# Vector-engine ordering of the slot-table offset removal, expert counts and first gathered-token copy in the MoE routing stage

A Trainium2 kernel in raw Bass, reviewed for correctness before it was run.

## The reference

~~~python
import math
import jax, jax.numpy as jnp
from jax import lax
import numpy as np
D_MODEL = 1024
BATCH = 1
SEQ = 256
DEPTH = 1
N_META = 16
S5_GROUP = 16
S5_GROUPS = 32
S5_WIDTH = S5_GROUP * S5_GROUPS
S5_STATE = 64
DT_MIN = 0.001
DT_MAX = 0.1
HG_HEADS = 4
HG_HEAD_DIM = 128
HG_WIDTH = HG_HEADS * HG_HEAD_DIM
CHUNK = 64
N_BRANCH = 2
IN_WIDTH = S5_WIDTH + 4 * HG_WIDTH + N_BRANCH * D_MODEL
IN_SPLITS = (S5_WIDTH, S5_WIDTH + HG_WIDTH, S5_WIDTH + 2 * HG_WIDTH,
             S5_WIDTH + 3 * HG_WIDTH, S5_WIDTH + 4 * HG_WIDTH)
N_EXPERTS = 32
TOP_K = 4
D_EXPERT = D_MODEL
SWIGLU_ALPHA = 1.702
SWIGLU_LIMIT = 7.0
MOE_BLOCK = 256
EPS = 1e-6
kernel_name = "hybrid_s5_hgrn2_moe_meta"
def rmsnorm(x, gain):
    x32 = x.astype(jnp.float32)
    y = x32 * lax.rsqrt(jnp.mean(x32 * x32, axis=-1, keepdims=True) + EPS)
    return (y * gain.astype(jnp.float32)).astype(x.dtype)
def s5_mixer(u, lam_re, lam_im, log_dt, b_re, b_im, c_re, c_im, d_skip, w_glu):
    f32 = jnp.float32
    bsz, seq_len, _ = u.shape
    u32 = u.astype(f32).reshape(bsz, seq_len, S5_GROUPS, S5_GROUP)
    lam = lax.complex(lam_re.astype(f32), lam_im.astype(f32))
    dt = jnp.exp(log_dt.astype(f32))[:, None]
    lam_bar = jnp.exp(lam * dt)
    b_mat = lax.complex(b_re.astype(f32), b_im.astype(f32))
    b_bar = ((lam_bar - 1.0) / lam)[:, :, None] * b_mat
    bu = jnp.einsum('gph,blgh->blgp', b_bar, u32.astype(jnp.complex64))
    a = jnp.broadcast_to(lam_bar, bu.shape)
    def combine(left, right):
        a_l, b_l = left
        a_r, b_r = right
        return a_r * a_l, a_r * b_l + b_r
    _, states = lax.associative_scan(combine, (a, bu), axis=1)
    c_mat = lax.complex(c_re.astype(f32), c_im.astype(f32))
    y = jnp.real(jnp.einsum('ghp,blgp->blgh', c_mat, states)) + d_skip.astype(f32) * u32
    y = jax.nn.gelu(y.reshape(bsz, seq_len, S5_WIDTH))
    return y * jax.nn.sigmoid(y @ w_glu.astype(f32))
def hgrn2_mixer(q, fpre, v, g, lb, gn_gain):
    f32 = jnp.float32
    bsz, seq_len, _ = q.shape
    f = lb + (1.0 - lb) * jax.nn.sigmoid(fpre.astype(f32))
    logf = jnp.log(f)
    k = 1.0 - f
    q = jax.nn.silu(q.astype(f32))
    v = v.astype(f32)
    pad = CHUNK - N_META
    def to_chunks(t):
        t = jnp.pad(t, ((0, 0), (pad, 0), (0, 0)))
        n_chunks = t.shape[1] // CHUNK
        t = t.reshape(bsz, n_chunks, CHUNK, HG_HEADS, HG_HEAD_DIM)
        return t.transpose(1, 0, 3, 2, 4)
    qc, kc, vc, lc = to_chunks(q), to_chunks(k), to_chunks(v), to_chunks(logf)
    bc = jnp.cumsum(lc, axis=3)
    causal = jnp.tril(jnp.ones((CHUNK, CHUNK), dtype=bool))[:, :, None]
    def step(state, inp):
        qi, ki, vi, bi = inp
        diff = bi[:, :, :, None, :] - bi[:, :, None, :, :]
        decay = jnp.exp(jnp.where(causal, diff, -jnp.inf))
        scores = jnp.einsum('bhid,bhjd,bhijd->bhij', qi, ki, decay)
        o = scores @ vi + jnp.einsum('bhid,bhde->bhie', qi * jnp.exp(bi), state)
        b_last = bi[:, :, -1:, :]
        state = (jnp.exp(b_last[:, :, 0, :, None]) * state
                 + jnp.einsum('bhjd,bhje->bhde', ki * jnp.exp(b_last - bi), vi))
        return state, o
    s0 = jnp.zeros((bsz, HG_HEADS, HG_HEAD_DIM, HG_HEAD_DIM), f32)
    _, o = lax.scan(step, s0, (qc, kc, vc, bc))
    o = o.transpose(1, 0, 3, 2, 4).reshape(bsz, -1, HG_HEADS, HG_HEAD_DIM)[:, pad:]
    o = o * lax.rsqrt(jnp.mean(o * o, axis=-1, keepdims=True) + EPS)
    o = o.reshape(bsz, seq_len, HG_WIDTH) * gn_gain.astype(f32)
    return o * jax.nn.silu(g.astype(f32))
def moe(xn, w_router, b_router, w_gate_up, b_gate_up, w_down, b_down):
    f32 = jnp.float32
    bsz, seq_len, d = xn.shape
    tokens = xn.reshape(-1, d)
    n_tok = tokens.shape[0]
    logits = (tokens @ w_router + b_router).astype(f32)
    top_logits, top_idx = lax.top_k(logits, TOP_K)
    top_w = jax.nn.softmax(top_logits, axis=-1)
    n_assign = n_tok * TOP_K
    flat_e = top_idx.reshape(-1).astype(jnp.int32)
    flat_tok = jnp.repeat(jnp.arange(n_tok, dtype=jnp.int32), TOP_K)
    flat_w = top_w.reshape(-1)
    order = jnp.argsort(flat_e)
    sorted_e = flat_e[order]
    counts = jnp.bincount(flat_e, length=N_EXPERTS).astype(jnp.int32)
    padded = (counts + MOE_BLOCK - 1) // MOE_BLOCK * MOE_BLOCK
    padded_end = jnp.cumsum(padded)
    padded_start = padded_end - padded
    start = jnp.cumsum(counts) - counts
    rank = jnp.arange(n_assign, dtype=jnp.int32) - start[sorted_e]
    dest = padded_start[sorted_e] + rank
    n_blocks = -(-n_assign // MOE_BLOCK) + N_EXPERTS
    n_rows = n_blocks * MOE_BLOCK
    row_tok = jnp.full((n_rows,), n_tok, dtype=jnp.int32).at[dest].set(flat_tok[order])
    row_w = jnp.zeros((n_rows,), f32).at[dest].set(flat_w[order])
    block_start = jnp.arange(n_blocks, dtype=jnp.int32) * MOE_BLOCK
    block_e = jnp.minimum(jnp.searchsorted(padded_end, block_start, side='right'), N_EXPERTS - 1)
    tokens_pad = jnp.concatenate([tokens, jnp.zeros((1, d), tokens.dtype)], axis=0)
    x_rows = tokens_pad[row_tok].reshape(n_blocks, MOE_BLOCK, d)
    def expert_block(args):
        xb, e = args
        gu = xb @ w_gate_up[e] + b_gate_up[e]
        gate = jnp.minimum(gu[:, ::2], SWIGLU_LIMIT)
        up = jnp.clip(gu[:, 1::2], -SWIGLU_LIMIT, SWIGLU_LIMIT)
        glu = gate * jax.nn.sigmoid(gate * SWIGLU_ALPHA)
        return ((up + 1.0) * glu) @ w_down[e] + b_down[e]
    y_rows = lax.map(expert_block, (x_rows, block_e)).reshape(n_rows, d)
    y = jax.ops.segment_sum(y_rows * row_w[:, None].astype(y_rows.dtype), row_tok,
                            num_segments=n_tok + 1)[:n_tok]
    return y.reshape(bsz, seq_len, d).astype(xn.dtype)
def setup_inputs(seed: int = 0) -> dict:
    key = jax.random.key(seed)
    ks = jax.random.split(key, 32)
    f32 = jnp.float32
    nrm = lambda k, shape, scale: jax.random.normal(k, shape, f32) * scale
    L_ = DEPTH
    x = jax.random.normal(ks[0], (BATCH, SEQ, D_MODEL), f32)
    meta_tokens = nrm(ks[1], (N_META, D_MODEL), 1.0)
    norm1_gain = 1.0 + nrm(ks[2], (L_, D_MODEL), 0.02)
    w_in = nrm(ks[3], (L_, D_MODEL, IN_WIDTH), D_MODEL ** -0.5)
    s5_lambda_re = -0.5 * jnp.exp(nrm(ks[4], (L_, S5_GROUPS, S5_STATE), 0.01))
    s5_lambda_im = (jnp.pi * jnp.arange(S5_STATE, dtype=f32))[None, None, :] + nrm(ks[5], (L_, S5_GROUPS, S5_STATE), 0.01)
    s5_log_dt = jax.random.uniform(ks[6], (L_, S5_GROUPS), f32, math.log(DT_MIN), math.log(DT_MAX))
    s5_b_re = nrm(ks[7], (L_, S5_GROUPS, S5_STATE, S5_GROUP), (2 * S5_GROUP) ** -0.5)
    s5_b_im = nrm(ks[8], (L_, S5_GROUPS, S5_STATE, S5_GROUP), (2 * S5_GROUP) ** -0.5)
    s5_c_re = nrm(ks[9], (L_, S5_GROUPS, S5_GROUP, S5_STATE), (2 * S5_STATE) ** -0.5)
    s5_c_im = nrm(ks[10], (L_, S5_GROUPS, S5_GROUP, S5_STATE), (2 * S5_STATE) ** -0.5)
    s5_d = nrm(ks[11], (L_, S5_GROUPS, S5_GROUP), 1.0)
    s5_w_glu = nrm(ks[12], (L_, S5_WIDTH, S5_WIDTH), S5_WIDTH ** -0.5)
    hgrn_lb_logits = nrm(ks[13], (L_ + 1, HG_WIDTH), 0.1)
    hgrn_norm_gain = 1.0 + nrm(ks[14], (L_, HG_WIDTH), 0.02)
    w_branch_s5 = nrm(ks[15], (L_, S5_WIDTH, D_MODEL), S5_WIDTH ** -0.5)
    w_branch_hgrn = nrm(ks[16], (L_, HG_WIDTH, D_MODEL), HG_WIDTH ** -0.5)
    w_out = nrm(ks[17], (L_, D_MODEL, D_MODEL), D_MODEL ** -0.5)
    norm2_gain = 1.0 + nrm(ks[18], (L_, D_MODEL), 0.02)
    w_router = nrm(ks[19], (L_, D_MODEL, N_EXPERTS), D_MODEL ** -0.5)
    b_router = nrm(ks[20], (L_, N_EXPERTS), 0.01)
    w_gate_up = nrm(ks[21], (L_, N_EXPERTS, D_MODEL, 2 * D_EXPERT), D_MODEL ** -0.5)
    b_gate_up = nrm(ks[22], (L_, N_EXPERTS, 2 * D_EXPERT), 0.01)
    w_down = nrm(ks[23], (L_, N_EXPERTS, D_EXPERT, D_MODEL), D_EXPERT ** -0.5)
    b_down = nrm(ks[24], (L_, N_EXPERTS, D_MODEL), 0.01)
    final_norm_gain = 1.0 + nrm(ks[25], (D_MODEL,), 0.02)
    return {"x": x, "meta_tokens": meta_tokens, "norm1_gain": norm1_gain, "w_in": w_in,
            "s5_lambda_re": s5_lambda_re, "s5_lambda_im": s5_lambda_im, "s5_log_dt": s5_log_dt,
            "s5_b_re": s5_b_re, "s5_b_im": s5_b_im, "s5_c_re": s5_c_re, "s5_c_im": s5_c_im,
            "s5_d": s5_d, "s5_w_glu": s5_w_glu, "hgrn_lb_logits": hgrn_lb_logits,
            "hgrn_norm_gain": hgrn_norm_gain, "w_branch_s5": w_branch_s5, "w_branch_hgrn": w_branch_hgrn,
            "w_out": w_out, "norm2_gain": norm2_gain, "w_router": w_router, "b_router": b_router,
            "w_gate_up": w_gate_up, "b_gate_up": b_gate_up, "w_down": w_down, "b_down": b_down,
            "final_norm_gain": final_norm_gain}
def reference(x, meta_tokens, norm1_gain, w_in, s5_lambda_re, s5_lambda_im, s5_log_dt,
              s5_b_re, s5_b_im, s5_c_re, s5_c_im, s5_d, s5_w_glu, hgrn_lb_logits,
              hgrn_norm_gain, w_branch_s5, w_branch_hgrn, w_out, norm2_gain, w_router, b_router,
              w_gate_up, b_gate_up, w_down, b_down, final_norm_gain):
    f32 = jnp.float32
    bsz = x.shape[0]
    meta = jnp.broadcast_to(meta_tokens[None].astype(x.dtype), (bsz, N_META, D_MODEL))
    h = jnp.concatenate([meta, x], axis=1)
    lower_bounds = jnp.cumsum(jax.nn.softmax(hgrn_lb_logits.astype(f32), axis=0), axis=0)
    for l in range(DEPTH):
        xn = rmsnorm(h, norm1_gain[l])
        proj = xn @ w_in[l]
        u, q, fpre, v, og, gates = jnp.split(proj, IN_SPLITS, axis=-1)
        y_s5 = s5_mixer(u, s5_lambda_re[l], s5_lambda_im[l], s5_log_dt[l], s5_b_re[l], s5_b_im[l],
                        s5_c_re[l], s5_c_im[l], s5_d[l], s5_w_glu[l])
        y_hg = hgrn2_mixer(q, fpre, v, og, lower_bounds[l], hgrn_norm_gain[l])
        gate_s5, gate_hg = jnp.split(jax.nn.sigmoid(gates.astype(f32)), N_BRANCH, axis=-1)
        merged = (gate_s5 * (y_s5 @ w_branch_s5[l].astype(f32))
                  + gate_hg * (y_hg @ w_branch_hgrn[l].astype(f32)))
        h = h + merged.astype(h.dtype) @ w_out[l]
        h = h + moe(rmsnorm(h, norm2_gain[l]), w_router[l], b_router[l], w_gate_up[l],
                    b_gate_up[l], w_down[l], b_down[l])
    y = rmsnorm(h, final_norm_gain)[:, N_META:]
    return y
_drawn_inputs = setup_inputs
def setup_inputs(seed=0):
    import zlib
    import numpy as np
    out = dict(_drawn_inputs(seed))
    spreads = {}
    factors = {'s5_lambda_re': 200.0,
     'hgrn_lb_logits': 3.065,
     'hgrn_norm_gain': 2.841,
     'b_gate_up': 8.0,
     'b_down': 8.0,
     'final_norm_gain': 21.922,
     's5_lambda_im': 27.776,
     's5_log_dt': 31.496,
     's5_b_re': 34.928,
     's5_b_im': 52.752,
     's5_c_re': 27.056,
     's5_c_im': 25.032}
    for name, (base, spread) in spreads.items():
        noise = np.random.default_rng([zlib.crc32(name.encode()), seed]).standard_normal(out[name].shape)
        drawn = base * np.exp(spread * noise) if base else spread * noise
        out[name] = __import__('jax').numpy.asarray(drawn.astype(out[name].dtype))
    for name, factor in factors.items():
        out[name] = (out[name] * factor).astype(out[name].dtype)
    return out
~~~

## The kernel before

This version failed with a data race:

~~~text
RaceCondition: Single-core race (core 0)
WRITE(rout) without proper synchronization with prior op READ(rout) which is DVE instruction #438, but this WRITE is only synchronized with DVE instructions through #436.
Prior Instruction I-4329 : DVE TensorScalarPtr out=[dt.float32@cst_set+512:[[1095, 128], [1, 64]]] in=[dt.float32@cst_set+1008:[[1095, 128], [1, 64]], 4096, dt.float32@rout_set+1152:[[1400, 128], [1, 1]]] op0=AluOpType.add reverse0=False op1=AluOpType.is_equal reverse1=False apply_transpose=False is_tensor_scalar_addr=False is_scalar_tensor_tensor=False is_tensor_tensor_scan=False negate_second_output=False  update:S[first_picks]++1
Current Instruction I-4330 : DVE TensorScalarPtr out=[dt.float32@rout_set+1152:[[1400, 128], [1, 32]]] in=[dt.float32@rout_set+1152:[[1400, 128], [1, 32]], -4096] op0=AluOpType.add reverse0=False op1=AluOpType.bypass reverse1=False apply_transpose=False is_tensor_scalar_addr=False is_scalar_tensor_tensor=False is_tensor_tensor_scan=False negate_second_output=False 
~~~

Parts that the change does not touch are left out, as marked.

~~~python
from contextlib import ExitStack
import numpy as np
import concourse.bass as bass
from concourse import mybir
F32 = mybir.dt.float32
I32 = mybir.dt.int32
U32 = mybir.dt.uint32
ALU = mybir.AluOpType
ACT = mybir.ActivationFunctionType
AX = mybir.AxisListType.X
P = 128
META, SEQ = 16, 256
TOK = META + SEQ
D = 1024
KD = D // P
W5 = 512
KW = W5 // P
HEADS = 4
STATES = 32 * 64
ST = STATES // P
TT = SEQ // P
E = 32
TOPK = 4
SLOTS = 64
EXTRA = 20
ITEMS = E + EXTRA
UP, DOWN = 4, 2
PIECES = UP + DOWN
PC = 4096
PLACES = 10
HEAD, ROUND = 2, 5
HOME = [4, 5, 2, 3, 8, 9, 6, 7, 0, 1]
RING = 8
EPS = 1e-6
LIMIT = 7.0
LEVELS = [64, 32, 16, 8, 4, 2, 1]
MAGIC = 1.5 * 2.0 ** 23
TWO_PI = 6.2831850
GELU_C = 2 * 0.7978845608028654
C_ID, C_TRI, C_MASK = 0, P, 2 * P
C_T = C_MASK + len(LEVELS) * 64
C_IE = C_T + TOK
C_IS = C_IE + E
C_GC = C_IS + SLOTS
C_GB = C_GC + 4
C_PI = C_GB + 2
C_SEL = C_PI + 1
C_ALL = C_SEL + META
# ... lines 49 to 68 left out
def build(nc, a, out):
    with ExitStack() as ctx:
        def sb(name, shape, dt=F32):
            return ctx.enter_context(nc.sbuf_tensor(name, shape, dt))
        def sem(name):
            return ctx.enter_context(nc.semaphore(name))
# ... lines 75 to 99 left out
        BEYOND = 6144
# ... lines 101 to 127 left out
        NT = TOK
# ... lines 129 to 183 left out
        lgq = at(mixed, 4864, TT, P)
        xgS = at(mixed, 5120, 512)
        brt = mixed[:, 5120:5120 + E]
        ysl = at(mixed, 5632, 512)
# ... lines 188 to 193 left out
        ps = [ctx.enter_context(nc.psum_tensor(f"ps{i}", [P, 512], F32)) for i in range(8)]
# ... lines 195 to 210 left out
        iwt = at(rout, 1264, TT, ITEMS + 2)
        slot, wt = ([table[:, t, 0:E] for t in range(TT)] for table in (islot, iwt))
        s = {}
        for n in """consts xload0 xload1 meta rows ident_in gain1_in gain1_turned gain1_ready s5rows bload cload glu_w branch5_w branchh_w out_w expert_rows
# ... lines 215 to 224 left out
                    rank_mm slot_ready tr_mm cnt_ready start_mm oh_ready item_mm idx_ready
                    rms_out pcol_in inv_m xm_ready ohb_used mixed sum_turned sumT_ready wrt_ready inv_ready count_ready og_used first_picks
                    pick_ready gathered xg_ready gate_in gate_sg h_done
                    ct_mm ct_ready ysl_ready comb0 comb1 added1 piece_used w_last xgs_ready xg_turned
                    grow_in down_bias last_sum
                    acol dch ach w_gate w_up ohb_ready h_turned hT_ready w_pickw var_in root_out""".split():
# ... lines 231 to 238 left out
        GROUPS = [0, 2, 1, 3, 4, 5, 6, 7, 8]
        NG = len(GROUPS)
        V_GROUP = 3
        SUM_PARTS = (NG, 0)
        PROJ = [(n, m) for n in range(NG) for m in range(3 if GROUPS[n] == V_GROUP else 4)]
        PROJ.insert(PROJ.index((V_GROUP + 1, 1)), SUM_PARTS)
        LOOP_TILES = [(3, 1), (2, 1), (2, 1), (1, 2), (2, 1), (2, 1), (2, 1), (2, 0)]
# ... lines 246 to 257 left out
        ALONE = PLACES + ROUND * PIECES
# ... lines 259 to 367 left out
        def _(act):
# ... lines 369 to 535 left out
            def lay_gathered(w, bank):
                act.wait_ge(s["gathered"], w + 1)
                f(xgS, ps[bank][:, :], ACT.Copy).then_inc(s["xgs_ready"], 1)
            act.wait_ge(s["gathered"], 1)
            f(xgS[:, 0:256], ps[6][:, 0:256], ACT.Copy).then_inc(s["xgs_ready"], 1)
            act.wait_ge(s["count_ready"], 1)
            n_items = act.value_load(idx[0:1, ITEMS:ITEMS + 1], min_val=E, max_val=ITEMS)
# ... lines 543 to 567 left out
        def _(pe):
# ... lines 569 to 811 left out
            logits(1, 6, 8, 5).then_inc(s["logit_mm"], 1)
            pe.wait_ge(s["first_picks"], 1)
            pe.wait_ge(s["x2_ready"], 1)
            gather_part(0)
# ... lines 816 to 824 left out
            add_bias(0)
            pe.wait_ge(s["pick_ready"], 1)
            pe.wait_ge(s["x2_ready"], 2)
            gather_part(1).then_inc(s["gathered"], 1)
            add_bias(1).then_inc(s["ohb_used"], 1)
            def slots_in_rows():
                pe.wait_ge(s["slot_ready"], 1)
                for t in range(TT):
                    tr(ps[7][0:E, t * P:(t + 1) * P], slot[t])
                    last = tr(ps[7][0:E, (2 + t) * P:(3 + t) * P], wt[t])
                last.then_inc(s["tr_mm"], 1)
# ... lines 836 to 847 left out
            def gather(w, bank):
                pe.wait_ge(s["pick_ready"], w + 1)
                for t in range(TT):
                    for h in range(2):
                        last = mm(ps[bank][SLOTS * h:SLOTS * (h + 1), :], pick[:, t, :], x2[:, t, 512 * h:512 * h + 512],
                                  t == 0, t == TT - 1)
                last.then_inc(s["gathered"], 1)
            def turn_gathered(w, bank):
                pe.wait_ge(s["xgs_ready"], w + 2)
                for j in range(4):
                    last = tr(ps[bank][:, j * P:(j + 1) * P], xgS.rearrange("p (c j) -> p j c", j=4)[:, j, :])
                last.then_inc(s["xg_turned"], 1)
            def turn_last(w1):
# ... lines 861 to 935 left out
        def _(dve):
            n_dch = [0]
            V = nc.vector
# ... lines 939 to 950 left out
            MU, AD, SU = ALU.mult, ALU.add, ALU.subtract
# ... lines 952 to 978 left out
            C = lambda j: s5w[:, j, :]
# ... lines 980 to 1075 left out
                after(z_im)
                n02 = mark(tt(rot[2][:, z], zim[:, z], sn[:, z], MU))
                n13 = mark(tt(rot[3][:, z], zim[:, z], co[:, z], MU))
                if i == 0:
                    dve.wait_ge(s["c_turned"], 1)
                if i >= 8 and i % 4 == 0:
                    dve.wait_ge(s["ysum"], i // 4 - 1)
                after(n02)
                tt(xre[i % 8], rot[0][:, z], rot[2][:, z], SU)
                after(n13)
                tt(xim[i % 8], rot[1][:, z], rot[3][:, z], AD).then_inc(s["xs5"], 1)
                if i + 2 < ST:
                    fraction(i + 2)
            dve.wait_ge(s["xs5"], ST)
            chunk = ((0, META), (META, META + P), (META + P, TOK))
            one = ones[:, 0:1]
            bc3 = bc.rearrange("p (a n) -> p a n", a=KW)
            kc3 = kc.rearrange("p (a n) -> p a n", a=KW)
            dve.wait_ge(s["ones_set"], 1)
            dve.wait_ge(s["logf"], 1)
            for h in range(HEADS):
                for lo, hi in chunk:
                    o = bT[:, h, lo:hi] if lo == 0 else bc3[:, h, lo - META:hi - META]
                    last = V.tensor_tensor_scan(o, one.to_broadcast([P, hi - lo]), bT[:, h, lo:hi], 0.0, MU, AD)
            link(last)
            dve.wait_ge(s["ysum"], ST // 4)
            tt(kh[:, :, 0:META], bT[:, :, META - 1:META].to_broadcast([P, HEADS, META]), bT[:, :, 0:META], SU)
            tt(kh[:, :, META:META + P], bc3[:, :, P - 1:P].to_broadcast([P, HEADS, P]), bc3[:, :, 0:P], SU)\
                .then_inc(s["kh_in"], 1)
            def level_decay(n):
                m = LEVELS[n]
                b = bc.rearrange("p (c m) -> p c m", m=2 * m)
                d = dec[n % 2].rearrange("p (c m) -> p c m", m=2 * m)
                mid = b[:, :, m - 1:m].to_broadcast([P, 1024 // (2 * m), m])
                tt(d[:, :, 0:m], mid, b[:, :, 0:m], SU)
                tt(d[:, :, m:2 * m], b[:, :, m:2 * m], mid, SU).then_inc(s["decay_in"], 1)
            qf = qT.rearrange("p a b -> p (a b)")
            stf = stot.rearrange("p a b -> p (a b)")
            def level_products(n):
                m = LEVELS[n]
                dve.wait_ge(s["decay_out"], n + 1)
                if n >= 1:
                    dve.wait_ge(s["level_mm"], n)
                g3 = lambda t: t.rearrange("p (c m) -> p c m", m=2 * m)
                tt(g3(qk)[:, :, 0:m], g3(dec[n % 2])[:, :, 0:m], g3(kc)[:, :, 0:m], MU)
                tt(g3(qk)[:, :, m:2 * m], g3(dec[n % 2])[:, :, m:2 * m], g3(qf)[:, :, m:2 * m], MU)\
                    .then_inc(s["level_in"], 1)
            def level_sum(n):
                m = LEVELS[n]
                dve.wait_ge(s["level_mm"], n + 1)
                mk = cst[:, C_MASK + 64 * n:C_MASK + 64 * (n + 1)].unsqueeze(1).to_broadcast([P, 8, 64])
                ins = tt(tmpl, ps[2 + n % 2][:, :].rearrange("p (a n) -> p a n", a=8), mk, MU)
                ins.then_inc(s["level_used"], 1)
                dve.wait_ge(s["level_used"], n + 1)
                so = stf.rearrange("p (c m) -> p c m", m=2 * m)[:, :, m:2 * m]
                ins = tt(so, so, tmpl.rearrange("p a b -> p (a b)").rearrange("p (c m) -> p c m", m=m), AD)
                if n == len(LEVELS) - 1:
                    ins.then_inc(s["stot_ready"], 1)
                else:
                    link(ins)
            level_decay(0)
            for t in range(KW):
                last = stt(y5[:, t, :], uT[:, t, META:TOK], pcol[:, 28 + t:29 + t],
                           ps[6 + t // 2][:, (t % 2) * SEQ:(t % 2 + 1) * SEQ], MU, AD)
            link(last)
            y_sq = mark(tt(yt, y5, y5, MU))
            dve.wait_ge(s["q_sig"], 1)
            tt(qT, qT, sg, MU).then_inc(s["kq_ready"], 1)
            after(y_sq)
            link(ts(yt, yt, 0.044715, 1.0, MU, AD))
            tt(yt, yt, y5, MU).then_inc(s["gelu_in"], 1)
            dve.wait_ge(s["kh_exp"], 1)
            dve.wait_ge(s["kc_ready"], 1)
            tt(kh[:, :, 0:META], kh[:, :, 0:META], kT[:, :, 0:META], MU)
            tt(kh[:, :, META:META + P], kh[:, :, META:META + P], kc3[:, :, 0:P], MU).then_inc(s["kh_ready"], 1)
            dve.wait_ge(s["kq_ready"], 1)
            level_products(0)
            level_decay(1)
            dve.wait_ge(s["og_sig"], 1)
            for h in range(HEADS):
                last = stt(ogT[:, h, :], ogT[:, h, :], pcol[:, 24 + h:25 + h], osg[:, h, :], MU, MU)
            last.then_inc(s["og_gated"], 1)
            dve.wait_ge(s["kh_turned"], 1)
            V.tensor_copy(khTm, ps[6][0:META, :])
            V.tensor_copy(khT, ps[7][:, :].rearrange("p (a n) -> p a n", a=4)).then_inc(s["khT_ready"], 1)
            dve.wait_ge(s["gelu_sig"], 1)
            tt(g5, y5, yt, MU).then_inc(s["g5_ready"], 1)
            dve.wait_ge(s["level_in"], 1)
            level_decay(2)
            dve.wait_ge(s["diag_mm"], 1)
            for b in range(2):
                last = tt(stot[:, 4 * b:4 * b + 4, :], ps[4 + b][:, :].rearrange("p (a n) -> p a n", a=4),
                          ident.unsqueeze(1).to_broadcast([P, 4, P]), MU)
            link(last)
            for n in range(1, len(LEVELS)):
                level_products(n)
                if n + 2 < len(LEVELS):
                    dve.wait_ge(s["level_in"], n + 1)
                    level_decay(n + 2)
                if n == 3:
                    dve.wait_ge(s["glu_sig"], 1)
                    tt(y5, g5, sg, MU).then_inc(s["y5_ready"], 1)
                if n == 4:
                    dve.wait_ge(s["g5_ready"], 1)
                    dve.wait_ge(s["eb_out"], 1)
                    tt(qe, eb, qf, MU).then_inc(s["qe_ready"], 1)
                level_sum(n - 1)
            level_sum(len(LEVELS) - 1)
            dve.wait_ge(s["st_mm"], 1)
            link(V.tensor_copy(st0, ps[6][:, :].rearrange("p (a n) -> p a n", a=4)))
            for h in range(HEADS):
                last = stt(st1[:, h, :], st0[:, h, :], eb[:, h * SEQ + P - 1:h * SEQ + P], ps[7][:, h * P:(h + 1) * P], MU, AD)
            last.then_inc(s["st1_ready"], 1)
            for b in range(2):
                dve.wait_ge(s["o2_ready"], b + 1)
                last = tt(orn[:, 512 * b:512 * b + 512], ps[4 + b][:, :],
                          ogT[:, 2 * b:2 * b + 2, :].rearrange("p a b -> p (a b)"), MU)
            last.then_inc(s["og_used"], 1)
            def merge(br, b):
                dve.wait_ge(s["gate_sig"], 2 * br + 2)
                dve.wait_ge(s["br_mm"], 8 * br + 2 * b + 2)
                return tt((mrg[:, 2 * b:2 * b + 2, :], gates[:, KD + 2 * b:KD + 2 * b + 2, :])[br],
                          ps[4 * br + b][:, :].rearrange("p (a n) -> p a n", a=2),
                          gates[:, br * KD + 2 * b:br * KD + 2 * b + 2, :], MU)
            for b in range(2):
                root = oms[:, 512 * b:512 * b + 512]
                dve.wait_ge(s["rms_out"], b + 1)
                link(V.reciprocal(root, root))
                tt(yh[:, 2 * b:2 * b + 2, :].rearrange("p a n -> p (a n)"), orn[:, 512 * b:512 * b + 512], root, MU)\
                    .then_inc(s["yh_ready"], 1)
            merge(0, 0)
            merge(0, 1)
            for b in range(2, 4):
                merge(0, b)
            for b in range(4):
                link(merge(1, b))
                tt(mrg[:, 2 * b:2 * b + 2, :], mrg[:, 2 * b:2 * b + 2, :], gates[:, KD + 2 * b:KD + 2 * b + 2, :], AD)\
                    .then_inc(s["mrg_ready"], 1)
            V.memset(ysl, 0.0).then_inc(s["ysl_ready"], 1)
            V.memset(pickw, 0.0)
            V.memset(neg, -float(SLOTS))
            V.memset(oh[:, ITEMS:ITEMS + 2], 0.0)
            V.memset(islot[:, :, ITEMS:ITEMS + 2], 0.0)
            V.memset(iwt[:, :, ITEMS:ITEMS + 2], 0.0)
            V.tensor_copy(oh[:, 0:E], ident[0:E, 0:E])
            for g in range(1, 4):
                V.tensor_copy(oh_up[g - 1][:, 0:E], ident[E * g:E * (g + 1), E * g:E * (g + 1)])
                last = V.memset(oh_up[g - 1][:, ITEMS:ITEMS + 2], 0.0)
            link(last)
            V.tensor_copy(idx[0:1, 0:E], iota_e[0:1, :])
            def expert_of(w):
                return V.tensor_copy(ohb, oh_all[:, bass.ds(w, 1)].to_broadcast([P, SLOTS]))
            expert_of(0).then_inc(s["ohb_ready"], 1)
            def add_mixers(n, t, lo, hi, bank):
                dve.wait_ge(s["wo_mm"], n)
                tt(x[:, t, lo:hi], ps[bank][:, 0:hi - lo], x[:, t, lo:hi], AD).then_inc(s["mixed"], 1)
            def second_norm(t):
                link(V.tensor_tensor_reduce(x2[:, t, :], x[:, t, :], x[:, t, :], 1.0, 0.0, MU, AD, small[:, 32 + t:33 + t]))
                ts(small[:, 32 + t:33 + t], small[:, 32 + t:33 + t], 1.0 / D, EPS, MU, AD).then_inc(s["var_in"], 1)
            def inverse(t):
                dve.wait_ge(s["root_out"], 4 + t)
                V.reciprocal(small[:, 34 + t:35 + t], small[:, 32 + t:33 + t]).then_inc(s["inv_ready"], 1)
            def chosen(t):
                dve.wait_ge(s["inv_ready"], t + 1)
                dve.wait_ge(s["logit_mm"], t + 1)
                link(stt(lg[t], ps[(1, 5)[t]][:, 0:E], small[:, 34 + t:35 + t], brt, MU, AD))
                link(V.max(mx[t], lg[t]))
                link(V.max_index(ix[:, t, :], mx[t], lg[t]))
                hit = at(rout, 640 + P * t, TOPK, E)
                link(tt(hit, iota_e.unsqueeze(1).to_broadcast([P, TOPK, E]), ix[:, t, 0:TOPK].unsqueeze(2).to_broadcast([P, TOPK, E]), ALU.is_equal))
                V.tensor_reduce(mask[t], hit.rearrange("p k e -> p e k"), AX, AD).then_inc(s["mask_ready"], 1)
                ts(nmx[t], mx[t][:, 0:1], -1.0, None, MU).then_inc(s["logits_in"], 1)
            def slots_of(t):
                link(stt(slot[t], mask[t], 4096.0, ps[(1, 5)[t]][:, 64:64 + E], MU, AD))
            def first_pick(t):
                return ts(pick[:, t, :], iota_s, 4096.0, slot[t][:, 0:1], AD, ALU.is_equal)
            def pick_part(t, w):
                return ts(pick[:, t, :], iota_s, islot[:, t, bass.ds(w, 1)], None, ALU.is_equal)
            def picks(w):
                pick_part(0, w)
                return pick_part(1, w)
            dve.wait_ge(s["router_w"], 16)
            tt(wrt, wrt, wide(gain2, E), MU).then_inc(s["wrt_ready"], 1)
            dve.wait_ge(s["router_b"], 16)
            add_mixers(1, 0, 0, 512, 0)
            add_mixers(2, 0, 512, 1024, 1)
            dve.wait_ge(s["mixed"], 2)
            second_norm(0)
            inverse(0)
            add_mixers(3, 1, 0, 512, 2)
            chosen(0)
            add_mixers(4, 1, 512, 768, 3)
            add_mixers(5, 1, 768, 1024, 0)
            dve.wait_ge(s["mixed"], 5)
            second_norm(1)
            dve.wait_ge(s["mask_ready"], 1)
            dve.wait_ge(s["rank_mm"], 1)
            slots_of(0)
            inverse(1)
            first_pick(0).then_inc(s["first_picks"], 1)
            ts(slot[0], slot[0], -4096.0, None, AD)
            chosen(1)
            dve.wait_ge(s["mask_ready"], 2)
            dve.wait_ge(s["rank_mm"], 2)
            slots_of(1)
            first_pick(1).then_inc(s["pick_ready"], 1)
            link(ts(slot[1], slot[1], -4096.0, None, AD))
            dve.wait_ge(s["gathered"], 1)
            V.tensor_copy(xgS[:, 256:512], ps[6][:, 256:512]).then_inc(s["xgs_ready"], 1)
            both = range(TT)
            dve.wait_ge(s["rank_mm"], 3)
            link(V.tensor_copy(cnt, ps[3][0:E, 0:1]))
            link(ts(cx, cnt, float(SLOTS), None, ALU.is_gt))
            for j in (2, 3):
                ins = stt(cx, cnt, float(SLOTS * j), cx, ALU.is_gt, AD)
                if j == 2:
                    link(ins)
            ins.then_inc(s["cnt_ready"], 1)
            dve.wait_ge(s["exped"], TT)
            link([tt(ex[t], ex[t], mask[t], MU) for t in both][-1])
            link([V.tensor_reduce(den[t], ex[t], AX, AD) for t in both][-1])
            link([V.reciprocal(den[t], den[t]) for t in both][-1])
            for t in both:
                last = ts(wt[t], ex[t], den[t], None, MU)
            last.then_inc(s["slot_ready"], 1)
            def take_gathered(w, bank):
                dve.wait_ge(s["xg_turned"], w + 1)
                tt(xgT.rearrange("p b j h n -> p (b j h) n"), ps[bank][:, :].rearrange("p (a n) -> p a n", a=KD),
                   wide(gain_x, SLOTS), MU).then_inc(s["xg_ready"], 1)
            def add_item(w):
                for t in range(TT):
                    dve.wait_ge(s[("comb0", "comb1")[t]], w + 1)
                    for b in range(2):
                        last = tt(x[:, t, 512 * b:512 * b + 512], ps[(6, 4)[t] + b][:, :], x[:, t, 512 * b:512 * b + 512], AD)
                last.then_inc(s["added1"], 1)
            take_gathered(0, 7)
            dve.wait_ge(s["slot_ready"], 1)
            for t in range(TT):
                last = V.tensor_copy(pickw[:, t, :, 0:E], wt[t].unsqueeze(1).to_broadcast([P, 2, E]))
            last.then_inc(s["w_pickw"], 1)
            dve.wait_ge(s["start_mm"], 1)
            V.tensor_copy(first, ps[3][0:E, 1:2])
            link(ts(half[:, 0:1], ps[3][0:1, 2:3], 1.0 / ROUND, 0.4, MU, AD))
            link(ts(half[:, 0:1], half[:, 0:1], MAGIC, None, AD))
            link(ts(half[:, 0:1], half[:, 0:1], MAGIC, None, SU))
            ts(idx[0:1, ITEMS + 2:ITEMS + 3], half[:, 0:1], float((E - HEAD) // ROUND), None, AD)
            ts(idx[0:1, ITEMS + 3:ITEMS + 4], half[:, 0:1], float((E - HEAD) // ROUND - 1), None, AD)
            ts(idx[0:1, ITEMS + 1:ITEMS + 2], half[:, 0:1], float(ROUND), float(E - 1), MU, AD)
            ts(idx[0:1, ITEMS:ITEMS + 1], half[:, 0:1], float(ROUND), float(E), MU, AD).then_inc(s["count_ready"], 1)
            js, ja, jb = (j3[:, EXTRA * k:EXTRA * (k + 1)] for k in range(3))
            link(ts(js, iota_e[0:E, 0:EXTRA], first, None, SU))
            ts(ja, js, 0.0, None, ALU.is_ge)
            link(ts(jb, js, cx, None, ALU.is_lt))
            link(tt(oh[:, E:ITEMS], ja, jb, MU))
            for g in range(1, 4):
                V.tensor_copy(oh_up[g - 1][:, E:ITEMS], oh[:, E:ITEMS])
            link(ts(js, js, 1.0, None, AD))
            tt(ohc, js, oh[:, E:ITEMS], MU)
            dve.wait_ge(s["tr_mm"], 1)
            V.tensor_copy(slT, ps[7][0:E, 0:SEQ])
            V.tensor_copy(wtT, ps[7][0:E, SEQ:2 * SEQ]).then_inc(s["oh_ready"], 1)
            dve.wait_ge(s["oh_ready"], 1)
            def add_item(w):
                for t in range(TT):
                    dve.wait_ge(s[("comb0", "comb1")[t]], w + 1)
                    for b in range(2):
                        last = tt(x[:, t, 512 * b:512 * b + 512], ps[(6, 4)[t] + b][:, :], x[:, t, 512 * b:512 * b + 512], AD)
                last.then_inc(s["added1"], 1)
            dve.wait_ge(s["item_mm"], 1)
            V.tensor_copy(idx[0:1, E:ITEMS], ps[7][0:1, 0:EXTRA]).then_inc(s["idx_ready"], 1)
            for t in range(TT):
                V.tensor_copy(islot[:, t, E:ITEMS], ps[6][:, P * t:P * t + EXTRA])
                last = V.tensor_copy(iwt[:, t, E:ITEMS], ps[6][:, P * t + 64:P * t + 64 + EXTRA])
            last.then_inc(s["added1"], 1)
            dve.wait_ge(s["added1"], 1)
            n_items = dve.value_load(idx[0:1, ITEMS:ITEMS + 1], min_val=E, max_val=ITEMS)
            def one_item(w, more=True):
                if more:
                    picks(w + 1).then_inc(s["pick_ready"], 1)
                dve.wait_ge(s["piece_used"], w * PIECES + UP)
                pair = [ps[b][:, :].rearrange("p (f g) -> p g f", g=2) for b in range(2)]
                for b in range(2):
                    last = ts(gt[:, 256 * b:256 * (b + 1)], pair[b][:, 0, :], LIMIT, None, ALU.min)
                last.then_inc(s["gate_in"], 1)
                for b in range(2):
                    last = ts(up[:, 256 * b:256 * (b + 1)], pair[b][:, 1, :], LIMIT, -LIMIT, ALU.min, ALU.max)
                last.then_inc(s["w_gate"], 1)
                dve.wait_ge(s["w_gate"], w + 1)
                stt(up, up, 1.0, gt, AD, MU).then_inc(s["w_up"], 1)
                dve.wait_ge(s["w_up"], w + 1)
                dve.wait_ge(s["gate_sg"], w + 1)
                tt(up, up, sgm, MU).then_inc(s["h_done"], 1)
                dve.wait_ge(s["h_turned"], w + 1)
                V.tensor_copy(hT, ps[3][:, :].rearrange("p (a b c) -> p a b c", a=4, b=2)).then_inc(s["hT_ready"], 1)
                dve.wait_ge(s["ct_mm"], w + 1)
                for t in range(TT):
                    for h in range(2):
                        last = ts(pickw[:, t, h, :], iota_s, islot[:, t, bass.ds(w, 1)], iwt[:, t, bass.ds(w, 1)],
                                  ALU.is_equal, MU)
                last.then_inc(s["w_pickw"], 1)
                if more:
                    take_gathered(w + 1, 1)
                add_item(w)
                if more:
                    dve.wait_ge(s["ohb_used"], w + 1)
                    expert_of(w + 1).then_inc(s["ohb_ready"], 1)
            last_item = dve.value_load(idx[0:1, ITEMS + 1:ITEMS + 2], min_val=E - 1, max_val=ITEMS - 1)
            with dve.Fori(0, last_item) as w:
                one_item(w)
            one_item(last_item, False)
            for t in range(TT):
                dve.wait_ge(s[("comb0", "comb1")[t]], n_items + 1)
                for b in range(2):
                    last = tt(x[:, t, 512 * b:512 * b + 512], ps[(6, 4)[t] + b][:, :], x[:, t, 512 * b:512 * b + 512], AD)
                last.then_inc(s["last_sum"], 1)
            dve.wait_ge(s["last_sum"], TT)
            dve.wait_ge(s["lastgain"], 16)
            for t in range(TT):
                dve.wait_ge(s["root_out"], 6 + t)
                link(V.reciprocal(small[:, 42 + t:43 + t], small[:, 40 + t:41 + t]))
                stt(x2[:, t, :], x[:, t, :], small[:, 42 + t:43 + t], fgain, MU, MU).then_inc(s["w_last"], 1)
_INS = ["x", "meta_tokens", "norm1_gain", "w_in", "s5_lambda_re", "s5_lambda_im", "s5_log_dt", "s5_b_re",
        "s5_b_im", "s5_c_re", "s5_c_im", "s5_d", "s5_w_glu", "hgrn_lb_logits", "hgrn_norm_gain", "w_branch_s5",
        "w_branch_hgrn", "w_out", "norm2_gain", "w_router", "b_router", "w_gate_up", "b_gate_up", "w_down",
        "b_down", "final_norm_gain"]
def kernel(**inputs):
    import concourse.bacc as bacc
    from concourse.bass_utils import run_bass_kernel_spmd
    nc = bacc.Bacc("TRN2", target_bir_lowering=False, num_devices=1)
    arrays = {n: np.ascontiguousarray(inputs[n]) for n in _INS}
    arrays["shape_consts"] = shape_constants()
    feeds, views = {}, {}
    for n, v in arrays.items():
        feeds[f"in_{n}"] = v
        views[n] = nc.dram_tensor(f"in_{n}", v.shape, mybir.dt.from_np(v.dtype), kind="ExternalInput").ap()
    out = nc.dram_tensor("out_0", (1, SEQ, D), F32, kind="ExternalOutput").ap()
    build(nc, views, out)
    r = run_bass_kernel_spmd(nc, [feeds], core_ids=[0])
    return r.results[0]["out_0"]
~~~

## The change

The routing stage builds one-hot picks from slot tables that carry a +4096 offset on chosen tokens, then removes the offset so that later items can compare plain slot numbers. The change removes each offset only after the pick that reads it has completed, using the semaphores those picks already raise. It also runs the expert-count chain before the Vector engine's half of the first gathered-token copy, so that the engine does useful work while the TensorE gather finishes.

~~~diff
--- before.py
+++ after.py
@@ -1272,17 +1272,17 @@
             dve.wait_ge(s["rank_mm"], 1)
             slots_of(0)
             inverse(1)
             first_pick(0).then_inc(s["first_picks"], 1)
-            ts(slot[0], slot[0], -4096.0, None, AD)
             chosen(1)
             dve.wait_ge(s["mask_ready"], 2)
             dve.wait_ge(s["rank_mm"], 2)
             slots_of(1)
             first_pick(1).then_inc(s["pick_ready"], 1)
+            dve.wait_ge(s["first_picks"], 1)
+            ts(slot[0], slot[0], -4096.0, None, AD)
+            dve.wait_ge(s["pick_ready"], 1)
             link(ts(slot[1], slot[1], -4096.0, None, AD))
-            dve.wait_ge(s["gathered"], 1)
-            V.tensor_copy(xgS[:, 256:512], ps[6][:, 256:512]).then_inc(s["xgs_ready"], 1)
             both = range(TT)
             dve.wait_ge(s["rank_mm"], 3)
             link(V.tensor_copy(cnt, ps[3][0:E, 0:1]))
             link(ts(cx, cnt, float(SLOTS), None, ALU.is_gt))
@@ -1290,8 +1290,10 @@
                 ins = stt(cx, cnt, float(SLOTS * j), cx, ALU.is_gt, AD)
                 if j == 2:
                     link(ins)
             ins.then_inc(s["cnt_ready"], 1)
+            dve.wait_ge(s["gathered"], 1)
+            V.tensor_copy(xgS[:, 256:512], ps[6][:, 256:512]).then_inc(s["xgs_ready"], 1)
             dve.wait_ge(s["exped"], TT)
             link([tt(ex[t], ex[t], mask[t], MU) for t in both][-1])
             link([V.tensor_reduce(den[t], ex[t], AX, AD) for t in both][-1])
             link([V.reciprocal(den[t], den[t]) for t in both][-1])
~~~

## The check

The check is the build for the chip, then a run in the instruction-level simulator with its race detector on. The run must end, and the outputs must be finite and agree with the reference within bounds. The ways it can end:

A. it passes
B. a data race: two accesses to the same memory (SBUF, PSUM or DRAM) that nothing orders, a PSUM bank conflict among them
C. a semaphore race: a wait that different increments can meet, or an increment or clear that is not ordered with a wait and can change what the wait sees
D. deadlock or hang: instructions wait on each other for ever, whether the build finds the cycle, the simulator stops, or the run times out
E. NaN or inf turns up in an output or on the way
F. wrong values: finite, but they differ from the reference by more than the check allows
G. a read of memory that was never written or still holds another tile's data, or an access out of bounds
H. the build refuses the kernel: no space, an operand or instruction that the hardware rules do not allow, or a check of the builder such as low-precision accumulation
I. the chip stops the program with an error

## The review, before the run

**The reported race on `rout` (columns 1152 to 1183, `slot[0]`).** The reader is `first_pick(0)`, which raises `first_picks` on completion. The in-place writer `ts(slot[0], slot[0], -4096.0, None, AD)` sits behind `dve.wait_ge(s["first_picks"], 1)`. Only that pick raises the semaphore, so a value of 1 means the read is done. The earlier write in `slots_of(0)` is covered by `link`.

**`slot[1]`.** `first_pick(1)` raises `pick_ready` to 1. The subtraction waits for `pick_ready` 1, and the next raise is in `one_item`, so no other increment can meet the wait.

**Later readers of the slot tables.** `slots_in_rows` on PE waits for `slot_ready`, raised by the last `wt` write. That write comes after `link(ts(slot[1], ...))`, which also covers the unlinked `slot[0]` write issued before it on the same queue. No other shown code reads `slot[0]` between `first_pick(0)` and its new subtraction. `chosen(1)` uses `hit` at 768 to 895, clear of 1152.

**`pick`.** PE reads tile 0 after `first_picks` and tile 1 after `pick_ready`. The next writer, `picks(1)`, follows `take_gathered(0, 7)`, which waits for `xg_turned` and therefore for the gather. Safe.

**`xgS` and its aliases.** `xgS` starts at column 5120 of `mixed`, where `brt` also lies. `chosen(1)` reads `brt` before `first_pick(1)`. ACT writes `xgS[:, 0:256]` only after `gathered`, which PE raises after waiting for `pick_ready`. The order holds transitively. The DVE half covers 5376 to 5631, below `ysl` at 5632.

**`xgs_ready` counts.** ACT and DVE each add 1 for the first gather. `turn_gathered(0, ...)` waits for `0 + 2`, so both halves are required. Each later item adds 1 from ACT against `w + 2`. ACT's next increment needs `gathered` 2, hence `pick_ready` 2, which DVE raises only after `xg_turned` 1. No premature wake-up exists.

**Deadlock from the moved copy.** DVE now needs `rank_mm` 3 before it supplies its half of `xgS`. This would hang only if PE waited for `xgs_ready` 2 before the count matmul. `rank_mm` 2 must be raised before PE's wait on `pick_ready`, because `slots_of(1)` needs it first. The count needs only the two masks, so it naturally follows the second rank in the omitted lines. `cnt_ready` now comes earlier relative to `gathered`, which can only relax a PE wait on it. ACT's `exped` does not depend on the copy.

**PSUM reuse.** Bank 6 is next written by the item matmuls, which the DVE code places after `oh_ready`, later than the copy. Bank 3 column 0 is read before `cnt_ready`, and `start_mm` results are read afterwards.

**Least trusted place.** ACT copies `ps[6][:, 0:256]` and DVE copies `ps[6][:, 256:512]`, both gated only on `gathered` 1. The Trainium skill's PSUM page says ScalarE and VectorE reads in one bank and quadrant collide even at disjoint columns. Nothing orders these two reads. The move delays the DVE read by the count chain but adds no edge. A byte-overlap race detector would accept it because both are reads of different columns; a detector working at bank level on read pairs would not. The earlier run stopped before reaching this pair, so it gives no evidence either way.

**Numerics and shapes.** The values are unchanged: chosen slots return to their rank and unchosen ones end below zero. The gather still accumulates tile 0 then tile 1. No new tensor, dtype or operand form appears, and no unwritten byte becomes readable.

Chances: A 64%, B 20%, C 2%, D 6%, E 1%, F 3%, G 2%, H 1%, I 1%.

Forecast: A

## The result

The version failed with a data race.

~~~text
PsumBankConflict: PSUM bank conflict (core 0): Activation READ(ps6) and the earlier DVE READ(ps6) both use PSUM bank 6, partitions 0-31, and nothing orders them: the earlier instruction is DVE instruction #453 and engine Activation is only synchronized with DVE instructions through #446. Two engines may not access one 2048-byte PSUM bank within the same 32-partition quadrant at the same time, reads included and whether or not their bytes overlap (here partitions 0-127 on DVE and 0-127 on Activation): the bank is one single-ported RAM per partition and the hardware does not arbitrate. On trn2 the NEFF runs to completion and NRT reports TRAINIUM_NC_ERROR_TYPE_PSUM_COLLISION (NRT_EXEC_COMPLETED_WITH_ERR, code 1004), a colliding read can return corrupted data and a colliding Activation or DVE write is mostly dropped; measured for every pairing of a PE write, an Activation read or write and a DVE read or write in one block, clean across quadrants and across banks. Order the two with a semaphore wait, or put them on different banks. (neuron-cc's scheduler fences such pairs, in a pass concourse does not run; Tile serializes the accesses to each PSUM bank.)
Prior Instruction I-4361 : DVE TensorCopy wait:S[gathered]>=1 out=[dt.float32@mixed_set+5376:[[14336, 128], [1, 256]]] in=[dt.float32@ps6_set+256:[[512, 128], [1, 256]]]  update:S[xgs_ready]++1
Current Instruction I-1114 : ACT Activation wait:S[gathered]>=1 out=[dt.float32@mixed_set+5120:[[14336, 128], [1, 256]]] in=[dt.float32@ps6_set:[[512, 128], [1, 256]], 0, 1, 0] func=ActivationFunctionType.Copy  update:S[xgs_ready]++1
~~~

## The repair

A later version passed the same check. Against the failing version:

~~~diff
--- before.py
+++ after.py
@@ -530,20 +530,19 @@
             root(3, small[:, 33:34])
             normed(1)
             act.wait_ge(s["logits_in"], TT)
             for t in range(TT):
                 f(ex[t], lg[t], ACT.Exp, bias=nmx[t]).then_inc(s["exped"], 1)
             nc.scalar.preload_act_table(ACT.Sigmoid)
             def lay_gathered(w, bank):
                 act.wait_ge(s["gathered"], w + 1)
                 f(xgS, ps[bank][:, :], ACT.Copy).then_inc(s["xgs_ready"], 1)
-            act.wait_ge(s["gathered"], 1)
-            f(xgS[:, 0:256], ps[6][:, 0:256], ACT.Copy).then_inc(s["xgs_ready"], 1)
+            lay_gathered(0, 6)
             act.wait_ge(s["count_ready"], 1)
             n_items = act.value_load(idx[0:1, ITEMS:ITEMS + 1], min_val=E, max_val=ITEMS)
             def combine_parts(w):
                 act.wait_ge(s["ct_mm"], w + 1)
                 f(ctr, ps[3][:, 0:SEQ], ACT.Copy).then_inc(s["ct_ready"], 1)
             combine_parts(0)
             last_item = act.value_load(idx[0:1, ITEMS + 1:ITEMS + 2], min_val=E - 1, max_val=ITEMS - 1)
             with act.Fori(0, last_item) as w:
                 act.wait_ge(s["gate_in"], w + 1)
@@ -847,19 +846,19 @@
                 mm(ps[7][0:1, 0:EXTRA], cst[0:E, C_PI:C_PI + 1], further, True, True).then_inc(s["item_mm"], 1)
             def gather(w, bank):
                 pe.wait_ge(s["pick_ready"], w + 1)
                 for t in range(TT):
                     for h in range(2):
                         last = mm(ps[bank][SLOTS * h:SLOTS * (h + 1), :], pick[:, t, :], x2[:, t, 512 * h:512 * h + 512],
                                   t == 0, t == TT - 1)
                 last.then_inc(s["gathered"], 1)
             def turn_gathered(w, bank):
-                pe.wait_ge(s["xgs_ready"], w + 2)
+                pe.wait_ge(s["xgs_ready"], w + 1)
                 for j in range(4):
                     last = tr(ps[bank][:, j * P:(j + 1) * P], xgS.rearrange("p (c j) -> p j c", j=4)[:, j, :])
                 last.then_inc(s["xg_turned"], 1)
             def turn_last(w1):
                 pe.wait_ge(s["w_pickw"], w1)
                 for t in range(TT):
                     last = tr(ps[3][:, t * P:(t + 1) * P], pickw[:, t, :, :].rearrange("p a b -> p (a b)"))
                 last.then_inc(s["ct_mm"], 1)
             def add_last(w):
@@ -1285,20 +1284,18 @@
             both = range(TT)
             dve.wait_ge(s["rank_mm"], 3)
             link(V.tensor_copy(cnt, ps[3][0:E, 0:1]))
             link(ts(cx, cnt, float(SLOTS), None, ALU.is_gt))
             for j in (2, 3):
                 ins = stt(cx, cnt, float(SLOTS * j), cx, ALU.is_gt, AD)
                 if j == 2:
                     link(ins)
             ins.then_inc(s["cnt_ready"], 1)
-            dve.wait_ge(s["gathered"], 1)
-            V.tensor_copy(xgS[:, 256:512], ps[6][:, 256:512]).then_inc(s["xgs_ready"], 1)
             dve.wait_ge(s["exped"], TT)
             link([tt(ex[t], ex[t], mask[t], MU) for t in both][-1])
             link([V.tensor_reduce(den[t], ex[t], AX, AD) for t in both][-1])
             link([V.reciprocal(den[t], den[t]) for t in both][-1])
             for t in both:
                 last = ts(wt[t], ex[t], den[t], None, MU)
             last.then_inc(s["slot_ready"], 1)
             def take_gathered(w, bank):
                 dve.wait_ge(s["xg_turned"], w + 1)
~~~

## Which parts matter

Each of these was run through the same check:

- only the part of the repair at lines 539 to 540 (from `act.wait_ge(s["gathered"], 1)`) of the failing version: failed with a data race, as before
- only the part of the repair at lines 856 to 856 (from `pe.wait_ge(s["xgs_ready"], w + 2)`) of the failing version: failed with a data race, as before
- only the part of the repair at lines 1294 to 1295 (from `dve.wait_ge(s["gathered"], 1)`) of the failing version: deadlocked ("DeadlockException: Deadlock detected! / simulate(): machine quiescent with 25 timeline(s) still parked — deadlock: /   core 0 I-107: parked on SemWait { wait: SyncWait { sync_type: semaphore, id: 226, ant_name: Some("piece_used"), wait_mode: sem_ge_imm, wait_value: Some(1), wait_reg: None }, receive_overhead_ns: 0 }")
- the repair without its part at lines 539 to 540 (from `act.wait_ge(s["gathered"], 1)`) of the failing version: gave wrong values ("output 0 (1, 256, 1024): relative error 4.222e-01 (under 2e-2 is asked for); farthest at (0, 95, 6): 69.12350463867188 for -47.811073303222656")
- the repair without its part at lines 856 to 856 (from `pe.wait_ge(s["xgs_ready"], w + 2)`) of the failing version: deadlocked ("DeadlockException: Deadlock detected! / simulate(): machine quiescent with 25 timeline(s) still parked — deadlock: /   core 0 I-107: parked on SemWait { wait: SyncWait { sync_type: semaphore, id: 226, ant_name: Some("piece_used"), wait_mode: sem_ge_imm, wait_value: Some(1), wait_reg: None }, receive_overhead_ns: 0 }")
- the repair without its part at lines 1294 to 1295 (from `dve.wait_ge(s["gathered"], 1)`) of the failing version: failed with a data race, as before

## Why

The two lines at fault read the same PSUM bank from two engines. ACT runs `f(xgS[:, 0:256], ps[6][:, 0:256], ACT.Copy)` and DVE runs `V.tensor_copy(xgS[:, 256:512], ps[6][:, 256:512])`. The wait in front of each is `gathered` reaching 1, and neither engine waits for the other's copy. The columns are disjoint, but both reads use bank 6 on partitions 0-127, so they share all four quadrants.

The numbers in the message follow from the code. The earlier message calls `first_pick(0)` DVE instruction #438, and nothing before that line changed. `chosen(1)` then issues six instructions, #439 to #444. `slots_of(1)` is #445 and `first_pick(1)` is #446.

After that come the two offset subtractions (#447, #448), the copy to `cnt` and the `cx` comparison (#449, #450), and the two `stt` steps (#451, #452). The DVE half copy is #453. The tool gives exactly these two numbers: prior instruction #453, and ACT synchronized through #446.

The path that gives ACT #446 is also visible. `first_pick(1)` raises `pick_ready`, PE waits for it before `gather_part(1)`, and that raises `gathered`, on which ACT waits. So ACT knows that the last pick is done and knows nothing of #447 to #453. The `exped` wait does not help, because it comes after the DVE copy and is met by ACT's earlier Exp instructions.

The change under test fixed the earlier fault: the subtraction from `slot[0]` now waits for `first_picks`. It moved the half copy behind the count chain but added no order between the two engines. The unordered pair was already in the previous version, whose run stopped at the `rout` race.

Deleting the DVE copy and its wait is what removes the race. Every run that kept those lines and used only part of the repair failed with a data race as before: ACT part alone, PE part alone, and the repair without the DVE deletion. No run that deleted them reported a race.

The other two parts keep the program right once the DVE half is gone. Without `lay_gathered(0, 6)`, no copy fills `xgS[:, 256:512]` with the first gather's data, and the output was wrong with relative error 4.222e-01. Without the change from `w + 2` to `w + 1`, the run deadlocked, as did the DVE deletion alone.

For the first gather, in that state, only ACT adds to `xgs_ready`, giving 1 against PE's wait for 2. ACT's next increment needs `gathered` 2, which needs `pick_ready` 2. DVE raises that only in `one_item`, which stands after `take_gathered(0, 7)` and its wait for `xg_turned` 1. PE raises `xg_turned` after the wait it is stuck on. The message prints only a timeline parked on `piece_used`, so this chain is read from the code.

The repair cures the fault: one engine reads the whole gathered bank, so this pair of reads is gone. The repair does not touch the slot-table lines, and they play no part in this failure. An alternative that keeps the split, with ACT waiting on a semaphore raised by the DVE copy, was not run. How much time the split saved is not shown.

## On a chip

Yes, if the two copies overlap in time: the Trainium skill's PSUM page reports measurements on trn2 in which ScalarE and VectorE reads of one bank and quadrant, disjoint columns included, raise `PSUM_COLLISION` (status 1004) and mostly return wrong data. Both copies start from the same `gathered` value, but DVE has the count chain ahead of its copy, and no run on a chip shows whether the two would really overlap here.

## The review in hindsight

The review named the exact pair, cited the collision rule for reads at disjoint columns, and wrote "Nothing orders these two reads. The move delays the DVE read by the count chain but adds no edge." It then chose another letter and gave this one 20%.

The step that went wrong is the weight put on "A byte-overlap race detector would accept it because both are reads of different columns". The review named the bank-level detector too, but left open which kind the check uses and forecast a pass. The check's definition of a data race counts a PSUM bank conflict, and such a conflict is a matter of bank and quadrant, not of bytes.

The code settles it before any run. Both operands are slices of `ps[6]` over all partitions, both waits are on `gathered`, and a count from `first_pick(1)` to the half copy shows seven DVE instructions, the half copy included, that no wait shown in front of ACT's copy covers. The remark that the earlier run gave no evidence about this pair was sound. It was a reason to judge the pair on the rule alone, and the rule said it was a fault.

The slot-table answers held up: the later version keeps those lines and passed. The failing run reached the DVE half copy, so the wait for `rank_mm` 3 did not hang there. The `xgs_ready` counts of the split copy were not tested to the end, because the run stopped at this pair.

## What to carry to other kernels

When one PSUM bank is evacuated by two engines in halves, splitting the columns does not make it safe: order the two copies with a semaphore, use different banks, or let one engine copy it all. A shared wait on the producer orders each reader after the write and says nothing about the readers among themselves. When a copy that also raises a semaphore is removed, change the surviving copy's range and the consumer's threshold together; here leaving out one gave wrong values and leaving out the other a deadlock. A run that stopped at an earlier race clears nothing behind it.
